# A change to a kernel

A Trainium2 kernel in raw Bass. Each change is traced through the code before it is run; then its result is given, and at the end why.

## The inputs

From the reference program:

~~~python
D_MODEL = 1024
BATCH = 1
SEQ = 512
DEPTH = 2
DEC_BATCH = 8
DEC_SEQ = 8
PAST_LEN = 2048
PAGE_SIZE = 128
N_A_LAYERS = DEPTH // 2
N_B_LAYERS = DEPTH - N_A_LAYERS
GROUP_SIZE = 16
N_GROUPS = D_MODEL // GROUP_SIZE
STATE_DIM = 64
HEAD_DIM = 64
N_Q_HEADS = D_MODEL // HEAD_DIM
N_KV_HEADS = max(1, N_Q_HEADS // 8)
Q_PER_KV = N_Q_HEADS // N_KV_HEADS
WINDOW = 128
WIN_BUF = min(WINDOW, PAST_LEN)
ATTN_SCALE = 1.0 / math.sqrt(HEAD_DIM)
PEER_HEADS = 8
N_KEYS = 128
N_EXPERTS = N_KEYS * N_KEYS
PEER_TOPK = 16
PEER_DKEY = 256
PEER_DHALF = PEER_DKEY // 2
PEER_BLOCK = 128
EPS = 1e-5
kernel_name = 'yoco_s5_swa_sink_peer_step'
~~~

The reference program's inputs, by name, type and shape:

~~~text
x_prompt: float32 [1, 512, 1024]
x_sample: float32 [8, 8, 1024]
state_ssm_re: float32 [1, 8, 64, 64]
state_ssm_im: float32 [1, 8, 64, 64]
cache_k_win: float32 [8, 128, 2, 64]
cache_v_win: float32 [8, 128, 2, 64]
norm_mix: float32 [2, 1024]
norm_ffn: float32 [2, 1024]
norm_kv: float32 [1024]
norm_final: float32 [1024]
ssm_lam_re: float32 [1, 64, 64]
ssm_lam_im: float32 [1, 64, 64]
ssm_log_dt: float32 [1, 64]
ssm_b_re: float32 [1, 64, 64, 16]
ssm_b_im: float32 [1, 64, 64, 16]
ssm_c_re: float32 [1, 64, 16, 64]
ssm_c_im: float32 [1, 64, 16, 64]
ssm_d: float32 [1, 1024]
ssm_w_glu: float32 [1, 1024, 2048]
w_kv: float32 [1024, 256]
w_q: float32 [1, 1024, 1024]
attn_sinks: float32 [1, 16]
w_o: float32 [1, 1024, 1024]
peer_w_q: float32 [2, 1024, 2048]
peer_sub_keys: float32 [2, 8, 2, 128, 128]
peer_u: float32 [2, 16384, 1024]
peer_v: float32 [2, 16384, 1024]
~~~

## The kernel

This version passes the check below. Parts that the changes do not touch are left out, as marked.

~~~python
from contextlib import ExitStack
import concourse.bass as bass
from concourse import mybir
ALU = mybir.AluOpType
ACT = mybir.ActivationFunctionType
AX = mybir.AxisListType
F32 = mybir.dt.float32
BF16 = mybir.dt.bfloat16
I32 = mybir.dt.int32
U32 = mybir.dt.uint32
P = 128
D = 1024
KT = D // P
SEQ, NSEQ, STEPS = 512, 8, 8
TOK = SEQ + NSEQ * STEPS
FULL = SEQ // P
TILES = FULL + 1
LAST = TOK - SEQ
Q = 8
CH = SEQ // Q
NC = CH + NSEQ
G, GS, SD = 64, 16, 64
PAIRS = G // 2
BLK = Q * GS
# ... lines 25 to 27 left out
WIDE = P + LAST
# ... lines 29 to 35 left out
        self.eng, self.sem, self.n = eng, sem, 0
# ... lines 37 to 45 left out
        self.eng, self.sem, self.n = eng, sem, 0
# ... lines 47 to 52 left out
PER_LAYER = 36
SLOTS = 2 * PER_LAYER
# ... lines 55 to 58 left out
class Slot:
    def __init__(self, number, layer, group, pair, tile, i):
        self.layer, self.group, self.pair, self.tile, self.i = layer, group, pair, tile, i
        self.packed = tile == FULL
        first = 16 * layer + 8 * group + 2 * pair
        self.heads = (first, first + 1) if self.packed else (first + i,)
        self.dve_rows = LAST_ROWS if number == SLOTS - 1 else DVE_ROWS if number in SHARED and not self.packed else ()
        self.rows = [k for k in range(TOPK) if k not in self.dve_rows]
        self.first = self.packed or i == 0
# ... lines 68 to 78 left out
PE_DONE = [sum(len(s.rows) for s in SLOT[:j]) for j in range(SLOTS + 1)]
DVE_DONE = [TOPK * j - PE_DONE[j] for j in range(SLOTS + 1)]
BLOCKS = [sum(s.last for s in SLOT[:j]) for j in range(SLOTS + 1)]
FIRST_USE = {q: min(j for j in range(SLOTS) if q in SLOT[j].heads) for q in range(32)}
LAST_USE = {q: max(j for j in range(SLOTS) if q in SLOT[j].heads) for q in range(32)}
TURNED_IN = {FIRST_USE[q] - 3: q for q in range(2, 32)}
# ... lines 85 to 90 stand in the diff
MIX_IN = {(3, 10): 0, (4, 10): 1, (6, 2): 2, (7, 10): 3, (8, 10): 4, (10, 1): 5}
NORM_IN = {10: 2, 11: 3, 12: 4, 30: 5, 31: 6, 48: 7, 50: 8, 51: 9}
FINAL_IN = {54: 0, 56: 1, 70: 2, 71: FULL}
# ... lines 94 to 101 left out
def query_columns(q):
    return slice(0, P if q in (24, 25) else 2 * P + LAST * (q // 8 % 2))
def x_in_psum(j, k):
    return j > 0 and not (SLOT[j].first and k < 2)
class Plan:
    def __init__(self):
        self.tensor, self.scalar, self.vector, self.bank = {}, {}, {}, {}
        self.at = 0
    def put(self, table, at, step):
        table.setdefault(divmod(at, TOPK), []).append(step)
        return at
    def room(self, at):
        j, k = divmod(at, TOPK)
        if j in TURNED_IN and j not in (49, 50):
            free = k not in QUERY_AT
# ... lines 117 to 119 left out
    def task(self, name, pieces, earliest=0):
        self.bank[name] = len(self.bank) % 2, len(self.bank) // 2
        self.at = max(self.at, earliest)
        for i in range(pieces):
            while len(self.tensor.get(divmod(self.at, TOPK), ())) >= self.room(self.at):
# ... lines 125 to 132 left out
    for half in range(2):
# ... lines 134 to 143 left out
def softmax_steps(plan, name, tile, steps, peak, free):
    start = max(peak + 2, free)
    for n, i in enumerate(steps):
        plan.put(plan.scalar, start + n, (name + "exp", tile, i))
    total = plan.put(plan.vector, start + len(steps) + 1, (name + "sum", tile, steps[0] // 4))
    return start + len(steps), {i: plan.put(plan.scalar, total + 2 + n, (name + "scale", tile, i))
                                for n, i in enumerate(steps)}
def attend(plan, group):
    first = 2 * group
    tiles = (first, first + 1)
# ... lines 154 to 194 left out
    for g in range(2):
# ... lines 196 to 198 left out
        if group and g == 0:
# ... lines 200 to 205 left out
            _, scores = softmax_steps(plan, "s", FULL, range(4), peak + 2, free + 2)
# ... lines 207 to 213 left out
        for half in range(2):
# ... lines 215 to 240 left out
def build(nc, io):
    with ExitStack() as ctx:
        def sb(name, shape, dt=F32):
            return ctx.enter_context(nc.sbuf_tensor(name, shape, dt))
        def sem(name):
            return ctx.enter_context(nc.semaphore(name))
# ... lines 247 to 259 left out
        U = area(8192, G, NC)
# ... lines 261 to 263 left out
        K = area(0, Q, G, GS)
# ... lines 265 to 307 left out
        GCOL = area(28352, 2, KT)
# ... lines 309 to 340 left out
        par = part(3, PAIRS)
        w = part(16, PAIRS)
        wi = part(PAIRS).bitcast(I32)
        pw = part(2, Q + 1, PAIRS)
        Bb = part(2, PAIRS, GS)
        w8 = w.rearrange("p (r i) q -> p r i q", r=2)
        h0 = part(2, NSEQ, PAIRS)
        hs = part(2, NSEQ, PAIRS)
        hf = part(2, PAIRS)
        dsk = part(G)[0:GS]
        dskip_gain = part(G)[0:GS]
        consts = part(2)
        tw = part(2, 4, PAIRS)
        st = part(4, Q)
        ps = ctx.enter_context(nc.psum_tensor("ps", [P, 8, 512], F32))
# ... lines 356 to 361 left out
        e_ready, ca_ready, zeroed = sem("e_ready"), sem("ca_ready"), sem("zeroed")
        b_in, c_in, skip_gain_in = sem("b_in"), sem("c_in"), sem("skip_gain_in")
        spread, bb_ready, b_scaled = sem("spread"), sem("bb_ready"), sem("b_scaled")
        ends_copied, glu_late_in, c_paired = sem("ends_copied"), sem("glu_late_in"), sem("c_paired")
        k_copied, k_kept, pair_cleared = sem("k_copied"), sem("k_kept"), sem("pair_cleared")
# ... lines 367 to 373 stand in the diff
        glu_in, h_in, gate_mm = sem("glu_in"), sem("h_in"), sem("gate_mm")
        gated, value_ready, mixed = sem("gated"), sem("value_ready"), sem("mixed")
# ... lines 376 to 430 left out
        def columns(tile):
            at = tile % 2 * P if tile < FULL else 2 * P
            return slice(at, at + (P if tile < FULL else LAST))
        UR = [list(range(7 * r, min(7 * r + 7, G))) for r in range(-(-G // 7))]
        WR = [(ri, 4 * r) for ri in range(2) for r in range(PAIRS // 4)]
        NU, NW = len(UR), len(WR)
        PR = PAIRS // 4
        VR = [list(range(6 * r, min(6 * r + 6, PAIRS))) for r in range(-(-PAIRS // 6))]
        def v_copy(copy, r, pairs, ri, g2):
# ... lines 440 to 442 left out
            src = ps[SD * ri:SD * ri + SD, b:b + 2, 0:half * 2 * NC].rearrange(
                "p a (q g n) -> p a q g n", g=2, n=NC)[:, :, :, g2, :]
            dst = V[SD * g2:SD * g2 + SD, ri, pairs[0]:pairs[0] + n, :].rearrange("p (a q) n -> p a q n", a=2)
            return copy(dst, src)
        def z_copy(copy, r):
            kt, half = r // 2, r % 2
            steps = slice(4 * half, 4 * half + 4)
# ... lines 450 to 453 left out
        def y_bank(r, g2):
            return ps[0:NC, 2 + 2 * (r % 3) + g2, :].rearrange("p (q t j) -> p q t j", q=4, j=GS)
        def within(r):
            return K[0:NC, :, 8 * r:8 * r + 8, :].rearrange("p t (q g) j -> p g q t j", g=2)
        def powers(t, ri, n):
            return t[:, ri].rearrange("p s q -> p q s").unsqueeze(3).to_broadcast([P, PAIRS, n, GS])
        def over(t, n):
            return t.unsqueeze(2).to_broadcast([P, PAIRS, n, GS])
        block = ctx.enter_context(nc.Block())
        @block.sync
        def _(sp):
# ... lines 465 to 474 left out
            sp.dma_start(dskip_gain, io["gains"][0, :].rearrange("(g j) -> j g", j=GS),
                         allow_slow_non_contiguous=True).then_inc(skip_gain_in, 16)
# ... lines 477 to 486 stand in the diff
            sp.dma_start(io["hs"], hs[:, :, :, :]).then_inc(states_out, 16)
            sp.dma_start(io["hf"], hf[:, :, :]).then_inc(states_out, 16)
            sp.wait_ge(y_ready, PR)
            sp.wait_ge(z_ready, 2 * KT)
# ... lines 491 to 518 left out
            for n, row in enumerate((4, 1)):
# ... lines 520 to 556 left out
            def store(t):
                n = P if t < FULL else LAST
                sp.wait_ge(y_ready2, FINALS.index(t) + 1)
# ... lines 560 to 570 left out
        def _(dve):
# ... lines 572 to 615 left out
            dve.tensor_scalar(w[:, 4, :], w[:, 4, :], -1.0, PI / 2, ALU.mult, ALU.add).then_inc(angles, 1)
# ... lines 617 to 656 left out
            u1, u2 = (TMP[:, i * 512:(i + 1) * 512].rearrange("p (a b) -> p a b", b=GS) for i in range(2))
# ... lines 658 to 662 left out
            tE = TMP[:, 0:PAIRS * n * GS].rearrange("p (q s j) -> p q s j", s=n, j=GS)
            for ri in range(2):
                out = E[:, ri].rearrange("p q (s j) -> p q s j", j=GS)[:, :, 1:Q]
                c(mul(out, powers(pw, 0, Q + 1)[:, :, 1:Q], over(Bb[:, ri], n)))
                if ri == 0:
                    spread_of_x(0)
                c(mul(tE, powers(pw, 1, Q + 1)[:, :, 1:Q], over(Bb[:, 1 - ri], n)))
                if ri == 0:
                    spread_of_x(1)
                dve.tensor_tensor(out, out, tE, ALU.add if ri else ALU.subtract).then_inc(e_ready, 1)
                dve.wait_ge(e_ready, ri + 1)
            dve.wait_ge(c_in, 16)
            tC = TMP.rearrange("p (q s j) -> p q s j", s=Q, j=GS)
            for ri in range(2):
                out = CA[:, ri, :, 1:Q + 1, :]
                c(mul(out, powers(pw, 0, Q + 1)[:, :, 1:Q + 1], over(CRAW[:, ri], Q)))
                c(mul(tC, powers(pw, 1, Q + 1)[:, :, 1:Q + 1], over(CRAW[:, 1 - ri], Q)))
                if ri:
# ... lines 681 to 688 left out
            for have in (1, 2, 4):
                x, y = w8[:, :, 0:have, :], w8[:, :, have - 1, :].unsqueeze(2).to_broadcast([P, 2, have, PAIRS])
# ... lines 691 to 693 left out
            def carry(out, now, v_in, power):
                n = out.shape[3]
                full = [P, 2, 2, PAIRS, n]
# ... lines 697 to 701 left out
                c(dve.tensor_tensor(out, v_in, products[:, 0], ALU.add))
                dve.tensor_tensor(out[:, 0], out[:, 0], products[:, 1, 1], ALU.subtract)
                c(dve.tensor_tensor(out[:, 1], out[:, 1], products[:, 1, 0], ALU.add))
# ... lines 705 to 716 left out
            dve.engine_nop().then_inc(scanned, 1)
            carry(hs.rearrange("p r b q -> p r q b"), h0.rearrange("p r b q -> p r q b"), V[:, :, :, CH:NC], 1)
            dve.engine_nop().then_inc(state_ready, 2)
# ... lines 720 to 732 stand in the diff
            def mean_square(n):
                t, x, _ = x_of(n)
                c(dve.scalar_tensor_tensor(x, H[:, t, :], 1.0, H[:, t, :], ALU.mult, ALU.mult,
                                           accum_out=rt[:, t, 0:1]))
                dve.tensor_scalar(rt[:, t, 0:1], rt[:, t, 0:1], 1.0 / D, EPS, ALU.mult, ALU.add).then_inc(ms_ready, 1)
# ... lines 738 to 744 left out
            def mix_whole(t):
# ... lines 746 to 748 left out
                dve.tensor_tensor(H[:, t, :], H[:, t, :], XNA[:, t, :], ALU.add).then_inc(mixed, 1)
                dve.wait_ge(mixed, t + 1)
            def mix_half(n):
                t, at = 2 + n // 2, n % 2 * 512
                rows = slice(0, P if t < FULL else LAST)
# ... lines 754 to 756 left out
                dve.tensor_tensor(H[rows, t, at:at + 512], H[rows, t, at:at + 512], SG[rows, :], ALU.add).then_inc(mixed, 1)
# ... lines 758 to 760 left out
            def halves(j, step):
                for i in range(2):
                    sc, sc2, v, at = SC[:, i, :], SC2[:, i, :], top[:, i, :], topi[:, i, :]
                    if step == 0:
                        if i == 0:
                            dve.wait_ge(sc_copied, j + 1)
                        route(dve.max(v[:, 0:8], sc))
                    elif step == 1:
                        if i == 0:
                            route.settle()
                        route(dve.max_index(at[:, 0:8], v[:, 0:8], sc))
                    elif step == 2:
                        route(dve.match_replace(sc2, v[:, 0:8], sc, LOWEST))
                    elif step == 3:
                        if i == 0:
                            route.settle()
                        route(dve.max(v[:, 8:16], sc2))
                    else:
                        if i == 0:
                            route.settle()
                        last = dve.max_index(at[:, 8:16], v[:, 8:16], sc2)
                if step == 4:
                    last.then_inc(halved, 1)
            def merge(j, step):
                if step == 0:
                    dve.wait_ge(halved, j + 1)
                    route(dve.tensor_tensor(CAND, top[:, 0, :].unsqueeze(2).to_broadcast([P, TOPK, TOPK]),
                                            top[:, 1, :].unsqueeze(1).to_broadcast([P, TOPK, TOPK]), ALU.add))
                elif step == 1:
                    route.settle()
                    route(dve.max(best_v[:, 0:8], cand))
                elif step == 2:
                    route.settle()
                    route(dve.max_index(best_i[:, 0:8], best_v[:, 0:8], cand))
                    route(dve.match_replace(cand2, best_v[:, 0:8], cand, LOWEST))
                elif step == 3:
                    route.settle()
                    dve.max(best_v[:, 8:16], cand2).then_inc(ranked, 1)
                else:
                    dve.wait_ge(ranked, j + 1)
                    route(dve.max_index(best_i[:, 8:16], best_v[:, 8:16], cand2))
            def name_experts(j, step):
                full = [P, 2, TOPK, TOPK]
                route.settle()
                if step == 0:
                    route(dve.tensor_scalar(ab[:, 0, :], best_i[:, :], 4, None, ALU.logical_shift_right))
                    route(dve.tensor_scalar(ab[:, 1, :], best_i[:, :], 15, None, ALU.bitwise_and))
                elif step == 1:
                    route(dve.tensor_tensor(EQ, ab[:, :, :].unsqueeze(3).to_broadcast(full),
                                            iota[:, :].unsqueeze(1).unsqueeze(1).to_broadcast(full), ALU.is_equal))
                elif step == 2:
                    route(mul(EQ, EQ, topi[:, :, :].unsqueeze(2).to_broadcast(full)))
                elif step == 3:
                    route(dve.tensor_reduce(picked[:, :, :], EQ, AX.X, ALU.add))
                else:
                    if j > 3:
                        dve.wait_ge(products, PE_DONE[j - 3])
                    dve.scalar_tensor_tensor(eid[:, j % 4, :], picked[:, 0, :], float(NKEY), picked[:, 1, :],
                                             ALU.mult, ALU.add).then_inc(eid_ready, 1)
# ... lines 820 to 822 left out
            def dot(j, k):
# ... lines 824 to 830 left out
                dve.tensor_tensor_reduce(UROWS[:, g % RING, :], UROWS[:, g % RING, :], x, 1.0, 0.0,
                                         ALU.mult, ALU.add, hp[:, j % 2, k:k + 1]).then_inc(dots, 1)
# ... lines 833 to 839 left out
            def add_row(j, k):
# ... lines 841 to 848 left out
                dve.scalar_tensor_tensor(H[:, t, :], VROWS[:, g % RING, :], av[:, j % 2, k:k + 1], H[:, t, :],
                                         ALU.mult, ALU.add).then_inc(rows_added, 1)
# ... lines 851 to 856 left out
            def final_square(t, n):
                dve.wait_ge(flushed, BLOCKS[max(j for j in range(SLOTS) if SLOT[j].tile == t) + 1])
                c(dve.scalar_tensor_tensor(YSQ[0:n, :], H[0:n, t, :], 1.0, H[0:n, t, :], ALU.mult, ALU.mult,
                                           accum_out=rt[0:n, t, 0:1]))
                dve.tensor_scalar(rt[0:n, t, 0:1], rt[0:n, t, 0:1], 1.0 / D, EPS, ALU.mult, ALU.add).then_inc(last_ms, 1)
            def final_scale(t, n):
                dve.wait_ge(last_root, FINALS.index(t) + 1)
# ... lines 864 to 866 left out
            def attention_mean(t):
                dve.wait_ge(a_squares, t + 1)
                dve.tensor_scalar(rt[:, t, 0:1], rt[:, t, 0:1], 1.0 / D, EPS, ALU.mult, ALU.add).then_inc(a_means, 1)
# ... lines 870 to 877 left out
            def mask_scores(t, i):
# ... lines 879 to 883 left out
                dve.scalar_tensor_tensor(PROBS[:, t % 2, :, h[0]:2, i, :],
                                         ps[:, bank_of(task), 0:n].rearrange("p (a h n) -> p a h n", a=2, n=P), SCALE,
                                         MASK.rearrange("p (h n) -> p h n", n=P)[:, h[0]:2, :].unsqueeze(1)
                                         .to_broadcast([P, KVH, len(h), P]), ALU.mult, ALU.add).then_inc(emptied_by(task), 1)
# ... lines 888 to 896 left out
            def inverse(m, done):
                c(dve.tensor_tensor(m[:, 2, :], m[:, 2, :], m[:, 3, :], ALU.add))
                dve.reciprocal(m[:, 2, :], m[:, 2, :]).then_inc(done, 1)
            def add_output(t, b):
# ... lines 901 to 903 left out
                dve.tensor_tensor(rows, rows, ps[0:tokens(t), bank_of(task), :], ALU.add).then_inc(emptied_by(task), 1)
            def sample_mask(r):
# ... lines 906 to 908 left out
                dve.scalar_tensor_tensor(SB[:, 2 * r:2 * r + 2, :],
                                         ps[:, bank_of(task), 0:2 * WIDE].rearrange("p (a b) -> p a b", a=2), SCALE,
                                         SMASK[:, 2 * r:2 * r + 2, :], ALU.mult, ALU.add).then_inc(emptied_by(task), 1)
# ... lines 912 to 947 left out
            def between(j, k):
# ... lines 949 to 954 left out
                else:
                    if j < SLOTS - 1 and k < 5:
                        merge(j + 1, k)
                    if j < SLOTS - 1 and 5 <= k < 10:
# ... lines 959 to 965 stand in the diff
                if (j, k) in MIX_IN:
                    mix_half(MIX_IN[j, k])
                for step in PLAN.vector.get((j, k), ()):
                    attend(*step)
# ... lines 970 to 993 left out
            def first_slot(k):
# ... lines 995 to 997 left out
                    mean_square(1)
                if k == 9:
# ... lines 1000 to 1021 stand in the diff
                        dot(j, k)
                        between(j, k)
                weigh(SLOTS - 1)
                for k in SLOT[-1].dve_rows:
                    add_row(SLOTS - 1, k)
                flush(SLOTS - 1)
            def route_first(j):
                for step in range(5):
                    halves(j, step)
                for step in range(5):
                    merge(j, step)
                for step in range(5):
                    name_experts(j, step)
                invert(j)
                for step in range(5):
                    halves(j + 1, step)
            dve.wait_ge(y_ready, PR)
# ... lines 1039 to 1051 left out
        def _(act):
# ... lines 1053 to 1063 left out
            for s in range(Q):
                act.activation(XN[0:NC, :, Q - 1 - s, :], X[0:NC, s, :].rearrange("p (g j) -> p g j", j=GS), ACT.Copy,
                               scale=st[0:NC, 3, s:s + 1]).then_inc(normed, 1)
            act.wait_ge(bb_ready, 1)
            for ri in range(2):
                act.copy(E[:, ri, :, 0:GS], Bb[:, ri]).then_inc(ends_copied, 1)
# ... lines 1070 to 1072 left out
            for r, groups in enumerate(UR):
                n = len(groups)
                turned_copy(r, U[:, groups[0]:groups[0] + n, :].rearrange("p g n -> p (g n)"), ps[:, r % 4, 0:n * NC])
# ... lines 1076 to 1078 left out
            for r, (ri, q0) in enumerate(WR):
                turned_copy(NU + r, WIN[:, q0:q0 + 4, :, ri, :],
                            ps[:, (NU + r) % 4, :].rearrange("p (q g n) -> p q g n", q=4, g=2))
            act.wait_ge(pair_cleared, 1)
            for ri in range(2):
                for g2 in range(2):
                    rows = slice(SD * g2, SD * g2 + SD)
                    act.activation(CPAIR[rows, ri, :, GS * g2:GS * g2 + GS], CRAW[rows, ri], ACT.Copy,
                                   scale=-1.0 if ri else 1.0).then_inc(c_paired, 1)
            for r, pairs in enumerate(VR):
                act.wait_ge(v_ready, r + 1)
                for ri in range(2):
                    for g2 in range(2):
                        v_copy(act.copy, r, pairs, ri, g2).then_inc(v_act, 1)
            for half in range(2):
# ... lines 1094 to 1113 stand in the diff
            def sigmoid(out, source, after, count):
                act.wait_ge(gate_mm, count)
                if after:
# ... lines 1117 to 1121 left out
            def sigmoid_half(n):
                rows = slice(0, P if 2 + n // 2 < FULL else LAST)
# ... lines 1124 to 1133 left out
            def turned_copy_of(q, half, at, count):
                act.wait_ge(turned_q, count)
                if half == 0 and q > 1:
                    act.wait_ge(sc_ready, LAST_USE[q - 2] + 1)
                act.copy(QTS[:, q % 2, half, at], ps[:, 5, at]).then_inc(turned_q_copied, 1)
# ... lines 1139 to 1160 left out
            def gelu(j):
                act.wait_ge(dots, TOPK * (j + 1))
                act.activation(ge[:, j % 2, :], hp[:, j % 2, :], ACT.Gelu).then_inc(gelus, 1)
            def diagonal(j, k):
# ... lines 1165 to 1167 left out
                i = s.rows.index(k)
# ... lines 1169 to 1175 left out
            def late_copies(tile):
# ... lines 1177 to 1181 left out
                act.copy(QTS[:, 1, :, columns(tile)], source[:, 1]).then_inc(turned_q_copied, 1)
# ... lines 1183 to 1275 left out
            def exponentials(t, i):
# ... lines 1277 to 1281 left out
                for a in range(KVH):
                    at = slice(2 * i + a, 2 * i + a + 1)
# ... lines 1284 to 1307 left out
            def attend(name, *at):
# ... lines 1309 to 1342 left out
                elif name == "sexp":
                    sample_exponentials(at[1])
# ... lines 1345 to 1351 stand in the diff
                    q = COPIED_IN[j]
# ... lines 1353 to 1363 stand in the diff
                if k == 3 and j in NORM_IN:
                    root(NORM_IN[j])
                if k == 7 and j in FINAL_IN:
                    final_root(FINAL_IN[j], tokens(FINAL_IN[j]))
# ... lines 1368 to 1377 stand in the diff
                act.wait_ge(last_ms, FINALS.index(t) + 1)
                act.activation(rt[0:n, t, 1:2], rt[0:n, t, 0:1], ACT.Sqrt).then_inc(last_root, 1)
            def slots():
                for j in range(SLOTS):
                    if j > 1 and SLOT[j].first:
# ... lines 1383 to 1389 left out
                gelu(SLOTS - 1)
                for k in range(TOPK):
                    diagonal(SLOTS - 1, k)
# ... lines 1393 to 1396 left out
            for q in range(2):
                for half in range(2):
                    turned_copy_of(q, half, columns(0), 2 * q + half + 1)
# ... lines 1400 to 1407 left out
        def _(pe):
            pe.wait_ge(ident_in, 16)
            pe.wait_ge(normed, Q)
            for r, groups in enumerate(UR):
                if r >= 4:
                    pe.wait_ge(turned_out, r - 3)
                for i, g in enumerate(groups):
# ... lines 1415 to 1417 left out
            for r, (ri, q0) in enumerate(WR):
                n = NU + r
                pe.wait_ge(e_ready, ri + 1)
                pe.wait_ge(turned_out, n - 3)
                for i in range(4):
                    mm = pe.transpose(ps[:, n % 4, i * P:(i + 1) * P], E[:, ri, q0 + i, :], ident[:, :])
                mm.then_inc(turned, 1)
            pe.wait_ge(turned_out, NU + NW)
            for r, pairs in enumerate(VR):
# ... lines 1427 to 1429 left out
                for i, q in enumerate(pairs):
                    for g2 in range(2):
                        b, j = 2 * (r % 4) + i // half, 2 * (i % half) + g2
                        mm = pe.matmul(ps[:, b, j * NC:(j + 1) * NC],
                                       WIN[:, q, g2, :, :].rearrange("p r n -> p (r n)"), U[:, 2 * q + g2, :],
# ... lines 1435 to 1438 left out
            for b in range(2):
                for q in range(16 * b, 16 * b + 16):
                    out = ps[:, 4 + b, q % 16 * 2 * GS:(q % 16 + 1) * 2 * GS]
                    for ri in range(2):
                        pe.matmul(out, E[:, ri, q, :], CPAIR[:, ri, q, :], start=(ri == 0 and q % 16 == 0), stop=False,
                                  skip_group_check=True)
                if b == 0:
# ... lines 1446 to 1457 stand in the diff
                pe.wait_ge(y_out, 2 * kt + 2)
                for r in (2 * kt, 2 * kt + 1):
                    if r > 1:
                        pe.wait_ge(z_dve if r % 2 else z_act, r // 2)
                    for i in range(4):
# ... lines 1463 to 1483 stand in the diff
                    out = ps[0:NC, 2 + 2 * (r % 3) + g2, (i // 2) * BLK:(i // 2 + 1) * BLK]
# ... lines 1485 to 1491 stand in the diff
            turn_z(KT - 1)
            pe.wait_ge(z_act, KT)
            pe.wait_ge(z_dve, KT)
            pe.wait_ge(glu_in, 16)
            def gate_part(t, bank, b, at, kt):
                n = P if t < FULL else LAST
                return pe.matmul(ps[0:n, bank, :], ZT[:, kt, t * P:t * P + n],
                                 WGLU[:, (kt + 4) % KT, at + 512 * b:at + 512 * (b + 1)], start=(kt == 0), stop=(kt == KT - 1))
            def gate_bank(t, bank, b, at):
                for kt in range(KT):
                    mm = gate_part(t, bank, b, at, kt)
                return mm
            def xt(n, parts):
# ... lines 1505 to 1511 left out
                if KT - 1 in parts:
                    mm.then_inc(xt_ready, 1)
            def queries(q, half, at, copied, parts):
                x = (XTB if q // 8 % 2 else XTA)[:, :, at]
                if 0 in parts:
                    pe.wait_ge(wq_in, wq_by(q // 2))
                    pe.wait_ge(turned_q_copied, copied)
                col = q % 2 * 2 * P + half * P
                for k in parts:
                    mm = pe.matmul(ps[:, 5, at], WQ[:, k, col:col + P], x[:, k, :], start=(k == 0), stop=(k == KT - 1))
                if KT - 1 in parts:
                    mm.then_inc(turned_q, 1)
            def late_queries(tile, k):
# ... lines 1525 to 1528 left out
                at = columns(tile)
                for m in (2 * k, 2 * k + 1):
                    part, kt = divmod(m, KT)
                    mm = pe.matmul(ps[:, 5, part * n:(part + 1) * n], WQ[:, kt, part * P:(part + 1) * P],
                                   XTB[:, kt, at], start=(kt == 0), stop=(kt == KT - 1))
                if k == TOPK - 1:
                    mm.then_inc(turned_q, 1)
            def scores(j):
                s = SLOT[j]
                pe.wait_ge(turned_q_copied, turned_by(j))
                if j:
                    pe.wait_ge(sc_copied, j)
                at = columns(s.tile)
                for n, q in enumerate(s.heads):
                    rows = slice(n * LAST, n * LAST + LAST) if s.packed else slice(0, P)
                    for i in range(2):
                        mm = pe.matmul(ps[rows, 2, i * P:(i + 1) * P], QTS[:, q % 2, i, at],
                                       KEYS[:, q // 2 % 2, q % 2 * 2 + i, :], start=True, stop=True)
                mm.then_inc(sc_ready, 1)
            def add_product(j, k):
# ... lines 1549 to 1551 left out
                i, g = s.rows.index(k), TOPK * j + k
                if s.first and i == 0 and BLOCKS[j]:
# ... lines 1554 to 1582 left out
            def keys_values(t, piece):
                task = "kv", t
                bank = begin(task, piece)
                if piece == 0:
                    await_both(pe, "ax", t)
                    pe.wait_ge(wkv_scaled, KT)
# ... lines 1589 to 1597 left out
            def attention_queries(group, i, piece):
                task = "q", group, i
                bank = begin(task, piece)
                if piece == 0:
                    await_both(pe, "ax", FULL if group else 1)
                    pe.wait_ge(wqa_scaled, KT * (group + 1))
# ... lines 1604 to 1608 left out
            def attention_scores(t, i):
# ... lines 1610 to 1613 left out
                first = max(t - 1, 0) * P
# ... lines 1615 to 1670 left out
            def turn_sample_probs(n):
# ... lines 1672 to 1674 left out
                rows, at = (slice(0, P), slice(0, P)) if n < 2 else (slice(0, LAST), slice(P, WIDE))
# ... lines 1676 to 1690 left out
            def attend(name, *at):
# ... lines 1692 to 1711 left out
                elif name == "sp":
                    turn_sample_probs(at[0])
                else:
# ... lines 1715 to 1734 stand in the diff
                    n, kt = divmod(GLU_STEP[j, k], KT)
                    n, value = divmod(n, 2)
                    if kt == 0:
                        pe.wait_ge(mixed if value else gated, n + 2)
                    mm = gate_part(2 + n // 2, 7 if value else 6, n % 2, 0 if value else D, kt)
                    if kt == KT - 1:
                        mm.then_inc(value_ready if value else gate_mm, 1)
                for step in PLAN.tensor.get((j, k), ()):
                    attend(*step)
            def slots():
                for j in range(SLOTS):
# ... lines 1746 to 1749 left out
                for k in range(TOPK):
                    add_product(SLOTS - 1, k)
# ... lines 1752 to 1756 left out
            for bank, b, at in banks:
                for kt in range(4, KT):
# ... lines 1759 to 1763 left out
            xt(0, range(KT))
            pe.wait_ge(xt_copied, 1)
            for q in range(2):
                for half in range(2):
                    queries(q, half, columns(0), 2 * q + half, range(KT))
                scores(q)
# ... lines 1770 to 1772 left out
                mm = gate_bank(1, b, b, 0)
            mm.then_inc(value_ready, 1)
# ... lines 1775 to 1782 stand in the diff
            c = Chain(pool, s_pool)
            pool.wait_ge(gain_in, 16)
            pool.wait_ge(b_in, 16)
            for g2 in range(2):
                rows = slice(SD * g2, SD * g2 + SD)
                gain = GAIN0[rows, :].rearrange("p (q g j) -> p g q j", g=2, j=GS)[:, g2]
                for ri in range(2):
                    pool.tensor_tensor(BRAW[rows, ri], BRAW[rows, ri], gain, ALU.mult).then_inc(b_scaled, 1)
# ... lines 1791 to 1794 left out
            pool.memset(CPAIR, 0.0).then_inc(pair_cleared, 1)
            pool.wait_ge(ident_in, 16)
# ... lines 1797 to 1807 stand in the diff
                    pool.wait_ge(eid_ready, j + 1)
                if g >= RING:
# ... lines 1810 to 1813 left out
            def gather_v(j, k):
                g = TOPK * j + k
                if g >= RING:
                    before, row = divmod(g - RING, TOPK)
                    if row in SLOT[before].rows:
                        pool.wait_ge(products, PE_DONE[before] + SLOT[before].rows.index(row) + 1)
                    else:
                        pool.wait_ge(rows_added, DVE_DONE[before] + SLOT[before].dve_rows.index(row) + 1)
# ... lines 1822 to 1824 left out
            for j in range(SLOTS):
# ... lines 1826 to 1829 left out
            for k in range(TOPK):
                gather_v(SLOTS - 1, k)
def _laid_out(inp):
    import numpy as np
    def states(a):
        a = np.moveaxis(a.reshape(*a.shape[:-2], PAIRS, 2, SD), (-2, -1), (0, 1))
# ... lines 1836 to 1838 left out
    lam = [f["ssm_lam_re"][0], f["ssm_lam_im"][0], np.broadcast_to(f["ssm_log_dt"][0][:, None], (G, SD))]
# ... lines 1840 to 1842 left out
    step, b, col = (row % STEPS)[:, :, None], np.arange(NSEQ)[None, :, None], np.arange(WIDE)[None, None, :]
    new = col - P
    seen = np.where(new < 0, step + P - col < P, (new // STEPS == b) & (new % STEPS <= step))
    smask = np.where(seen, 0.0, NEG).astype(np.float32)
    out = {
# ... lines 1848 to 1855 left out
        "dskip": f["ssm_d"][0].reshape(G, GS).T,
# ... lines 1857 to 1874 left out
def kernel(**inputs):
# ... lines 1876 to 1888 left out
    def groups(a):
# ... lines 1890 to 1897 left out
~~~

## The check

Each version is built for the chip and then run in the instruction-level simulator with its race detector on. The run must end, and the outputs must be finite and agree with the reference within bounds. A version can fail by a data race, a semaphore race, a deadlock, NaN or inf, wrong values, a read of memory that it has not written, or a refusal by the build. The simulator fills memory that was never written with NaN and refuses most reads of bytes that still belong to an earlier tile.

## Change 1, to the kernel above

~~~diff
--- before.py
+++ after.py
@@ -85,6 +85,7 @@
 COPIED_IN = {FIRST_USE[q] - 2: q for q in range(2, 32)}
 LATE_IN = {51: 3, 52: FULL}
 QUERY_AT = (0, 2, 4, 6, 10, 12, 14, 15)
+FIRST_QUERY_AT = tuple(range(8, 16))
 GLU_AT = [(j, k) for j in range(2, 10) for k in range(TOPK) if j not in TURNED_IN or k not in QUERY_AT]
 GLU_STEP = {at: n for n, at in enumerate(GLU_AT)}
 GATE_IN = {(3, 1): 0, (4, 1): 1, (5, 1): 2, (7, 1): 3, (8, 1): 4, (9, 1): 5}
@@ -367,7 +368,7 @@
         within_ready, within_copied, y_added = sem("within_ready"), sem("within_copied"), sem("y_added")
         s_pool = sem("s_pool")
         turned, turned_out = sem("turned"), sem("turned_out")
-        skip_made, k_in, k_ready = sem("skip_made"), sem("k_in"), sem("k_ready")
+        skip_made, k_in, k_ready = sem("skip_made"), [sem(f"k_in{half}") for half in range(2)], sem("k_ready")
         v_ready, v_act = sem("v_ready"), sem("v_act")
         scanned, y_ready, y_out = sem("scanned"), sem("y_ready"), sem("y_out")
         z_ready, z_act, z_dve = sem("z_ready"), sem("z_act"), sem("z_dve")
@@ -477,10 +478,12 @@
             sp.dma_start(fold[:, :], io["fold"]).then_inc(fold_in, 16)
             sp.wait_ge(normed, 6)
             sp.dma_start(CRAW, io["s5c"]).then_inc(c_in, 16)
-            sp.wait_ge(k_copied, 2)
-            for t in range(Q - 1):
-                sp.wait_ge(zeroed, max(t - 2, 1))
-                sp.dma_start(K[GS * (Q - 1 - t):P, t], K[0:GS * (t + 1), Q - 1]).then_inc(k_in, 16)
+            for half in range(2):
+                sp.wait_ge(k_copied, half + 1)
+                groups = slice(half * PAIRS, (half + 1) * PAIRS)
+                for t in range(Q - 1):
+                    sp.wait_ge(zeroed, max(3 * half + t - 2, 1))
+                    sp.dma_start(K[GS * (Q - 1 - t):P, t, groups], K[0:GS * (t + 1), Q - 1, groups]).then_inc(k_in[half], 16)
             glu = io["w_glu"].rearrange("(k p) n -> p k n", p=P)
             sp.wait_ge(state_ready, 2)
             sp.dma_start(WGLU[:, 4:8, :], glu[:, 0:4, :]).then_inc(glu_in, 16)
@@ -720,13 +723,12 @@
             def z_copies(kt):
                 dve.wait_ge(z_ready, 2 * kt + 2)
                 z_copy(dve.tensor_copy, 2 * kt + 1).then_inc(z_dve, 1)
-            dve.wait_ge(within_copied, 2 * (PR - 3))
+            dve.wait_ge(within_copied, 2 * PR)
             for r in range(PR):
-                if r >= 3:
-                    dve.wait_ge(y_ready, r + 1)
-                    for g2 in range(2):
-                        kept = within(r)[:, g2]
-                        dve.tensor_tensor(kept, y_bank(r, g2), kept, ALU.add).then_inc(y_added, 1)
+                dve.wait_ge(y_ready, r + 1)
+                for g2 in range(2):
+                    kept = within(r)[:, g2]
+                    dve.tensor_tensor(kept, y_bank(r, g2), kept, ALU.add).then_inc(y_added, 1)
                 if r:
                     z_copies(r - 1)
             z_copies(KT - 1)
@@ -959,7 +961,7 @@
                         name_experts(j + 1, k - 5)
                     if 1 < j < SLOTS - 2 and 10 <= k < 15:
                         halves(j + 2, k - 10)
-                if j < SLOTS - 1 and k == 12:
+                if j < SLOTS - 1 and k == (15 if j == 1 else 12):
                     invert(j + 1)
                 if j > 0 and k in SLOT[j - 1].dve_rows:
                     add_row(j - 1, k)
@@ -1000,22 +1002,18 @@
                     refine(1)
                     normalise(1)
             def second_slot(k):
-                if k < 5:
-                    halves(2, k)
-                elif k < 10:
-                    merge(2, k - 5)
-                elif k < 13:
-                    name_experts(2, k - 10)
-                elif k == 13:
+                if 4 <= k < 9:
+                    halves(2, k - 4)
+                elif 9 <= k < 14:
+                    merge(2, k - 9)
+                elif k == 14:
+                    for step in range(3):
+                        name_experts(2, step)
+                elif k == 15:
                     name_experts(2, 3)
                     name_experts(2, 4)
-                elif k == 14:
-                    halves(3, 0)
-                    halves(3, 1)
-                    halves(3, 2)
-                else:
-                    halves(3, 3)
-                    halves(3, 4)
+                    for step in range(5):
+                        halves(3, step)
             def slots():
                 for j in range(SLOTS):
                     for k in range(TOPK):
@@ -1094,20 +1092,18 @@
                 act.wait_ge(k_ready, half + 1)
                 act.copy(K[:, Q - 1, half * PAIRS:(half + 1) * PAIRS, :],
                          ps[:, 4 + half, :].rearrange("p (g j) -> p g j", j=GS)).then_inc(k_copied, 1)
-            for i, r in enumerate(range(3, PR)):
-                act.wait_ge(within_ready, i + 1)
+            for r in range(PR):
+                act.wait_ge(within_ready, r + 1)
                 for g2 in range(2):
                     act.copy(within(r)[:, g2], y_bank(r, g2)).then_inc(within_copied, 1)
             def z_copies(kt):
                 act.wait_ge(z_ready, 2 * kt + 1)
                 z_copy(act.copy, 2 * kt).then_inc(z_act, 1)
             for r in range(PR):
-                act.wait_ge(y_ready, r + 1)
                 for g2 in range(2):
-                    if r >= 3:
-                        act.wait_ge(y_added, 2 * (r - 3) + g2 + 1)
+                    act.wait_ge(y_added, 2 * r + g2 + 1)
                     z = Z[0:NC, :, 8 * GS * r:8 * GS * (r + 1)].rearrange("p t (q g j) -> p g q t j", g=2, j=GS)
-                    act.activation(z[:, g2], within(r)[:, g2] if r >= 3 else y_bank(r, g2), ACT.Gelu).then_inc(y_out, 1)
+                    act.activation(z[:, g2], within(r)[:, g2], ACT.Gelu).then_inc(y_out, 1)
                 if r:
                     z_copies(r - 1)
             z_copies(KT - 1)
@@ -1345,7 +1341,7 @@
                 else:
                     scale_sample_probs(at[1])
             def beside(j, k):
-                if k == 9 and j in TURNED_IN:
+                if k == (11 if j == 1 else 9) and j in TURNED_IN:
                     q = TURNED_IN[j]
                     turned_copy_of(q, 0, query_columns(q), turned_before(q, 1))
                 if k == 2 and j in COPIED_IN:
@@ -1353,11 +1349,11 @@
                     turned_copy_of(q, 1, query_columns(q), turned_before(q, 2))
                 if k == 2 and j - 1 in LATE_IN:
                     late_copies(LATE_IN[j - 1])
-                if k == 3 and j == 1:
+                if k == 1 and j == 1:
                     sc_copy(2)
-                if k == 6 and 0 < j < SLOTS - 2:
+                if k == (11 if j == 1 else 6) and 0 < j < SLOTS - 2:
                     sc_copy(j + 2)
-                if k == 8 and j < SLOTS - 1:
+                if k == (14 if j == 1 else 8) and j < SLOTS - 1:
                     softmax(j + 1)
                 if (j, k) in GATE_IN:
                     sigmoid_half(GATE_IN[j, k])
@@ -1368,10 +1364,11 @@
                 if k == 10 and j == 0:
                     root(1)
                     xt_copy(1)
-                    for q, half in ((0, 0), (0, 1), (1, 0)):
-                        turned_copy_of(q, half, columns(1), 2 * q + half + 5)
+                    for half in range(2):
+                        turned_copy_of(0, half, columns(1), half + 5)
                 if k == 0 and j == 1:
-                    turned_copy_of(1, 1, columns(1), 8)
+                    for half in range(2):
+                        turned_copy_of(1, half, columns(1), half + 7)
                 for step in PLAN.scalar.get((j, k), ()):
                     attend(*step)
             def final_root(t, n):
@@ -1446,12 +1443,10 @@
                     pe.wait_ge(skip_made, 1)
                 pe.matmul(ps[:, 4 + b, :], ident[0:GS, :], SKIP[:, 32 * b:32 * b + 32, :].rearrange("p g j -> p (g j)"),
                           start=False, stop=True, skip_group_check=True).then_inc(k_ready, 1)
-            pe.wait_ge(k_in, 16 * (Q - 1))
-            pe.wait_ge(k_copied, 2)
             def within_chunks(r):
                 for i in range(8):
                     out = ps[0:NC, 2 + 2 * (r % 3) + i % 2, (i // 2) * BLK:(i // 2 + 1) * BLK]
-                    mm = pe.matmul(out, U[:, 8 * r + i, :], K[:, :, 8 * r + i, :], start=(i < 2), stop=(r >= 3 and i > 5),
+                    mm = pe.matmul(out, U[:, 8 * r + i, :], K[:, :, 8 * r + i, :], start=(i < 2), stop=(i > 5),
                                    skip_group_check=True)
                 return mm
             def turn_z(kt):
@@ -1463,21 +1458,24 @@
                         mm = pe.transpose(ps[:, r % 2, i * NC:(i + 1) * NC],
                                           Z[0:NC, 4 * (r % 2) + i, kt * P:(kt + 1) * P], ident[0:NC, 0:NC])
                     mm.then_inc(z_ready, 1)
-            for i, r in enumerate(range(3, PR)):
-                if i >= 3:
-                    pe.wait_ge(within_copied, 2 * (i - 2))
+            for r in range(PR):
+                if r == 0:
+                    pe.wait_ge(k_copied, 1)
+                if r % 4 == 0:
+                    pe.wait_ge(k_in[r // 4], 16 * (Q - 1))
+                if r == 1:
+                    pe.wait_ge(k_copied, 2)
+                if r >= 3:
+                    pe.wait_ge(within_copied, 2 * (r - 2))
                 within_chunks(r).then_inc(within_ready, 1)
-            for r in range(3):
-                pe.wait_ge(within_copied, 2 * ((3, 4, 2)[r] + 1))
-                within_chunks(r)
             pe.wait_ge(scanned, 1)
             pe.wait_ge(ca_ready, 2)
             pe.wait_ge(ends_copied, 4)
             for r in range(PR):
-                if 3 <= r < 6:
-                    pe.wait_ge(y_out, 2 * (r - 2))
-                if r >= 6:
-                    pe.wait_ge(y_added, 2 * (r - 5))
+                if r >= 3:
+                    pe.wait_ge(y_added, 2 * (r - 2))
+                else:
+                    pe.wait_ge(within_copied, 2 * (7, 8, 6)[r])
                 for i in range(8):
                     q, g2 = 4 * r + i // 2, i % 2
                     rows = slice(SD * g2, SD * g2 + SD)
@@ -1485,7 +1483,7 @@
                     for ri in range(2):
                         mm = pe.matmul(out, HP[rows, ri, q, :],
                                        CA[rows, ri, q, 1:Q + 1, :].rearrange("p s j -> p (s j)"),
-                                       start=(r >= 3 and i < 2 and ri == 0), stop=(ri == 1), skip_group_check=True)
+                                       start=(i < 2 and ri == 0), stop=(ri == 1), skip_group_check=True)
                 mm.then_inc(y_ready, 1)
                 if r:
                     turn_z(r - 1)
@@ -1715,20 +1713,21 @@
                     weigh_sample_values(*at)
             def beside(j, k):
                 if k == 0 and j == 1:
-                    queries(1, 1, columns(1), 7, range(KT))
-                if j in TURNED_IN and k in QUERY_AT:
+                    for half in range(2):
+                        queries(1, half, columns(1), 6 + half, range(KT))
+                    scores(2)
+                places = FIRST_QUERY_AT if j == 1 else QUERY_AT
+                if j in TURNED_IN and k in places:
                     q = TURNED_IN[j]
-                    if k == 0:
+                    if k == places[0]:
                         if q < 8:
                             pe.wait_ge(xt_copied, 2)
                         else:
                             await_both(pe, "xt", {1: FULL, 2: TILES + 1, 3: TILES + (2 if q < 26 else FULL)}[q // 8])
-                    half, first = divmod(2 * QUERY_AT.index(k), KT)
+                    half, first = divmod(2 * places.index(k), KT)
                     queries(q, half, query_columns(q), turned_before(q, half), range(first, first + 2))
                 if j in LATE_IN:
                     late_queries(LATE_IN[j], k)
-                if k == 0 and j == 1:
-                    scores(2)
                 if k == 4 and 0 < j < SLOTS - 2:
                     scores(j + 2)
                 if (j, k) in GLU_STEP:
@@ -1775,8 +1774,8 @@
             pe.wait_ge(gated, 2)
             xt(1, range(KT))
             pe.wait_ge(xt_copied, 2)
-            for q, half in ((0, 0), (0, 1), (1, 0)):
-                queries(q, half, columns(1), 2 * q + half + 4, range(KT))
+            for half in range(2):
+                queries(0, half, columns(1), half + 4, range(KT))
             slots()
         @block.gpsimd
         def _(pool):
@@ -1797,11 +1796,13 @@
             pool.tensor_tensor(SKIP, ident[0:GS, 0:GS].unsqueeze(1).to_broadcast([GS, G, GS]),
                                dsk.unsqueeze(2).to_broadcast([GS, G, GS]), ALU.mult).then_inc(skip_made, 1)
             pool.memset(K[:, 0:4], 0.0).then_inc(zeroed, 1)
-            pool.wait_ge(k_ready, 2)
-            pool.memset(K[0:SD, 4], 0.0).then_inc(zeroed, 1)
             pool.wait_ge(ca_ready, 2)
-            pool.memset(K[0:2 * GS, 5], 0.0).then_inc(zeroed, 1)
-            pool.memset(K[0:GS, 6], 0.0).then_inc(zeroed, 1)
+            for half in range(2):
+                pool.wait_ge(k_ready, half + 1)
+                groups = slice(half * PAIRS, (half + 1) * PAIRS)
+                pool.memset(K[0:SD, 4, groups], 0.0).then_inc(zeroed, 1)
+                pool.memset(K[0:2 * GS, 5, groups], 0.0).then_inc(zeroed, 1)
+                pool.memset(K[0:GS, 6, groups], 0.0).then_inc(zeroed, 1)
             def gather_u(j, k):
                 g = TOPK * j + k
                 if k == 0:
~~~

### Trace

1. Hunks in order.
   - Adds `FIRST_QUERY_AT = range(8, 16)`.
   - `k_in` becomes two semaphores.
   - SP copies K in two halves of groups.
   - DVE adds all eight y rounds into K and waits `within_copied` 16.
   - DVE `invert(2)` moves to k=15 of slot 1, and `second_slot` is re-spaced.
   - ACT copies all eight `within` rounds, and its Gelu always reads K.
   - ACT moves `turned_copy_of`, `sc_copy`, `softmax` and the q=1 copies.
   - PE reorders `within_chunks`, and the y matmuls now start their own groups.
   - PE moves `queries(1, 0)`, `scores(2)` and the q=2 queries.
   - Pool zeroes K slots 4 to 6 per half.

2. Zeroing counts. Pool increments `zeroed` to 1 for `K[:, 0:4]`. Half 0 gives 2, 3, 4 for t=4, 5, 6, and half 1 gives 5, 6, 7. SP waits `max(3 * half + t - 2, 1)`. In half 0, t=0..3 wait 1, t=4 waits 2 and t=6 waits 4. In half 1, t=3 waits 4, t=4 waits 5 and t=6 waits 7. For t=4 the DMA writes rows 48:128 and the memset covers 0:64, so the overlap 48:64 is written only after its zeroing. For t=5 and 6 the rows 32: and 16: meet the memset edges exactly. No element stays unwritten.

3. Do the early writes hit something PE still reads? Half 0 now starts after `k_ready` 1, while PE may read E, CPAIR and SKIP for half 1. The `area` lines for SKIP, CPAIR and CRAW are left out. Slots 0 to 3 were already cleared on all partitions before `k_ready`, so nothing live sits there. SKIP is 64*16 = 1024 columns, exactly one K slot, and CPAIR is 2*32*32 = 2048, two slots. With slot-aligned placement, columns 0:512 of a slot hold what half 0 has finished reading. All of slots 4 to 6 now also wait `ca_ready` 2. The printed lines show no conflict, though the placement itself cannot be confirmed.

4. Source of the K copies. SP waits `k_copied` half+1. ACT writes `K[:, 7]` in halves of 32 groups, and the DMA reads that same half. PE waits each `k_in[half]` for 16*7 = 112, the full count of its seven DMAs. The Trainium skill's DMA page says only the full count means landed data. The two halves have separate semaphores, so half 1 cannot fill half 0's count.

5. Within rounds. r=0 reads groups 0..7 into banks 2, 3; r=1 uses 4, 5; r=2 uses 6, 7. The K product sat in banks 4, 5, and PE waits `k_copied` 2 before r=1. Banks 2, 3 held V round 5; ACT's copies of V precede its K copies on a strict FIFO queue, and r=0 waits `k_copied` 1. At r=4 PE waits `k_in[1]`, where groups 32 and up begin. r=3 waits `within_copied` 2 (round 0 read out), and r=7 waits 10 (round 4, also banks 4, 5).

6. ACT overwrites `within(r)`, which is K rows 0:72. Could a copy DMA still read slot 7 there? `within_ready` follows PE's wait for all seven DMAs of that half. Rounds 0..3 touch only groups 0..31, disjoint from half 1's copies. This closes.

7. The y matmuls. Rounds 0, 1, 2 wait `within_copied` 14, 16, 12. The last within users of their bank pairs are rounds 6, 7 and 5, needing exactly those counts. r=3 waits `y_added` 2 (round 0) and r=7 waits 10 (round 4). `start=(i < 2 and ri == 0)` fires once in each of the two banks, over the quadrants of rows 0:72. By the skill's PSUM page that clears the bank's bits, so later columns overwrite on ri=0 and add on ri=1. The within part is no longer in PSUM: it is in K, and DVE adds it for every r. No term is dropped or doubled.

8. Cycle test for this phase. DVE's wait for 16 needs only PE's within loop and ACT's copies. PE then issues y0, y1, `turn_z(0)`; that needs `y_out` 2, hence `y_added` 2, hence `y_ready` 1. DVE round 1 needs `y_ready` 2, incremented before `turn_z(0)`. The last trip, `turn_z(7)`, needs `y_out` 16 from `y_added` 16 and `y_ready` 8. It moves. DVE reads at most one PSUM operand, and turned Z uses banks 0, 1.

9. Query counts. PE before the slots gives `turned_q` 5, 6; ACT at (0, 10) waits 5, 6 and raises `turned_q_copied` to 6. PE at (1, 0) waits 6, then 7; ACT waits 7, then 8. The order (0,0), (0,1), (1,0), (1,1) is unchanged, so `turned_by`, `turned_before` and any WQ reload wait on these counts keep their meaning. `scores(2)` follows, and `sc_copy(2)` moves to k=1, after it.

10. q=2 queries. `FIRST_USE[2]` is 4, so `TURNED_IN[1]` is 2. Index 0..3 at k=8..11 gives half 0, parts 0..7; index 4..7 at k=12..15 gives half 1. ACT copies half 0 at k=11, just when PE finishes it, and PE needs that copy at k=12. Does the zero margin deadlock? The order of `beside` and the diagonal or product within a step is left out. The old (1, 0) pair already had ACT's count-8 copy meeting a query of the same step, so a same-step meeting is served by that order. The copy also waits `sc_ready` 3, given at (1, 0). In `beside` it precedes `sc_copy(3)`, so the copy itself does not wait for `sc_copy(3)`.

11. Routing in slot 1. `sc_copy(2)` on ACT k=1 precedes DVE `halves(2)` at k=4..8. `sc_copy(3)` at k=11 lies after `halved` 3 at k=8, so SC is free; `halves(3)` at k=15 then needs `sc_copied` 4. `merge(2)` runs k=9..13, with `ranked` at k=12; `softmax(2)` is at ACT k=14 and `invert(2)` at DVE k=15. Each need points to an earlier step. Three `name_experts` steps in one k each begin with `route.settle()`, and `halves` steps 1, 3, 4 settle themselves. `scores(3)` at k=4 waits `sc_copied` 3, met by k=1.

12. Plan interplay. `room` still uses `QUERY_AT` for j=1, but `GLU_AT` starts at j=2, and attention work on the first layer's finished tiles belongs to later slots. `eid_ready` 3 at k=15 still precedes slot 2's DVE work, and no wait there runs backward.

13. Forecast: every traced count closes. The riskiest new access is the half-0 zeroing and copying of K slots 4 to 6 while PE works on half 1. Its line is `pool.wait_ge(k_ready, half + 1)` with column halves matching the matmul halves; the unseen area offsets leave some doubt. The same-step meeting at k=11 is the second risk. A pass is expected.

Verdict before the run: it passes the check (chance of passing: 82 in 100).

### Result

The version passed the check. It also gave the right result on a Trainium2 chip.

## Why change 1 passed

A near version failed with a data race:

~~~text
PsumBankConflict: PSUM bank conflict (core 0): PE WRITE(ps) and the earlier Activation READ(ps) both use PSUM bank 5, partitions 0-31, and nothing orders them: the earlier instruction is Activation instruction #78 and engine PE is only synchronized with Activation instructions through #77.
Prior Instruction I-8812 : ACT TensorCopy wait:S[k_ready]>=2 out=[dt.float32@arena_set+7680:[[52224, 128], [1, 512]]] in=[dt.float32@ps_set+2560:[[4096, 128], [1, 512]]]  update:S[k_copied]++1
[cut]
~~~

From that version to this one:

~~~diff
--- before.py
+++ after.py
@@ -1460,7 +1460,10 @@
                     mm.then_inc(z_ready, 1)
             for r in range(PR):
+                if r == 0:
+                    pe.wait_ge(k_copied, 1)
                 if r % 4 == 0:
                     pe.wait_ge(k_in[r // 4], 16 * (Q - 1))
-                    pe.wait_ge(k_copied, r // 4 + 1)
+                if r == 1:
+                    pe.wait_ge(k_copied, 2)
                 if r >= 3:
                     pe.wait_ge(within_copied, 2 * (r - 2))
@@ -1473,5 +1476,5 @@
                     pe.wait_ge(y_added, 2 * (r - 2))
                 else:
-                    pe.wait_ge(within_copied, 2 * (PR - 2 + r if r < 2 else PR - 2))
+                    pe.wait_ge(within_copied, 2 * (7, 8, 6)[r])
                 for i in range(8):
                     q, g2 = 4 * r + i // 2, i % 2
~~~

The easiest place to break is the start of PE's within rounds. `within_chunks(1)` writes banks `2 + 2 * (r % 3) + i % 2` = 4 and 5. ACT's K copies read the same banks through `ps[:, 4 + half, :]`. `if r == 1: pe.wait_ge(k_copied, 2)` orders them, and at r=0, on banks 2 and 3, `k_copied` 1 is enough.

The near version waited `k_copied, r // 4 + 1`, so round 1 ran behind only `k_copied` 1. Its message shows the ACT copy that waits `S[k_ready]>=2` and reads `ps_set+2560`. 2560 / 512 is bank 5, so this is the half-1 copy, ordered only through #77. The PE write is not named, but is likely round 1. The rule comes from the message, and the PSUM page agrees: two engines on one bank and quadrant need ordering.

The second differing line guards the y matmuls. Rounds 0, 1 and 2 reuse banks last held by within rounds 6, 7 and 5, which need `within_copied` 14, 16 and 12. The near version gave 12, 14 and 12, two short at r=0 and r=1. The printed message does not report this (not run alone). `2 * (7, 8, 6)[r]` gives the exact counts.

Within sums are kept in K. DVE adds every round, so `start=(i < 2 and ri == 0)` loses nothing.

The trace in hindsight. The forecast was right. Step 5 decided it, with "PE waits `k_copied` 2 before r=1", and step 7 gave the exact counts 14, 16, 12.

Step 3 guessed slot-aligned placement from left-out `area` lines. Step 10 used `FIRST_USE[2]` = 4 and a same-step order, and step 12 placed attention work in later slots; these too rest on left-out lines. The pass shows no race in the K zeroing and no deadlock at k=11 in this version, but does not prove the assumed placement. Step 13 ranked the zeroing as the riskiest access, while the near run broke at the bank reuse that step 5 had closed.

To carry over. When a whole-phase wait is split into per-half waits, list for each PE round the PSUM banks it writes and their last reader on another engine, and recount the wait by bank as well as by the SBUF data the round needs.
